# A change to a kernel

A Trainium2 kernel in Tile. Each change is traced through the code before it is run; then its result is given, and at the end why.

## The inputs

From the reference program:

~~~python
D_MODEL = 1024
BATCH = 1
SEQ = 1024
DEPTH = 1
EPS = 1e-6
NEG_INF = -1e30
Q_BLOCK = 128
MLA_HEADS = 8
MLA_NOPE = 64
MLA_ROPE = 32
MLA_V = 64
MLA_Q_RANK = 384
MLA_KV_RANK = 256
ROPE_THETA = 10000.0
NSA_HEADS = 8
NSA_KV_HEADS = 2
NSA_REP = NSA_HEADS // NSA_KV_HEADS
NSA_DH = 64
L_CMP = 32
D_CMP = 16
CMP_HID = 128
L_SEL = 64
N_SEL = 16
W_WIN = 512
D_MIX = MLA_HEADS * MLA_V + NSA_HEADS * NSA_DH
NSA_KV = NSA_KV_HEADS * NSA_DH
D_IN = MLA_Q_RANK + MLA_KV_RANK + MLA_ROPE + NSA_HEADS * NSA_DH + 6 * NSA_KV + 3 * NSA_HEADS
D_FF = 2816
CONV_W = 3
kernel_name = 'mla_nsa_hybrid_convffn'
_drawn_inputs = setup_inputs
def setup_inputs(seed: int = 0) -> dict:
    key = jax.random.key(seed)
    ks = jax.random.split(key, 20)
    f32 = jnp.float32
    L = DEPTH
    def nrm(k, shape, fan_in):
        return jax.random.normal(k, shape, f32) * (fan_in ** -0.5)
    def gain(k, shape):
        return 1.0 + 0.01 * jax.random.normal(k, shape, f32)
    return {
        'x': jax.random.normal(ks[0], (BATCH, SEQ, D_MODEL), f32),
        'attn_norm': gain(ks[1], (L, D_MODEL)),
        'w_in': nrm(ks[2], (L, D_MODEL, D_IN), D_MODEL),
        'q_norm': gain(ks[3], (L, MLA_Q_RANK)),
        'kv_norm': gain(ks[4], (L, MLA_KV_RANK)),
        'w_uq': nrm(ks[5], (L, MLA_Q_RANK, MLA_HEADS * (MLA_NOPE + MLA_ROPE)), MLA_Q_RANK),
        'w_ukv': nrm(ks[6], (L, MLA_KV_RANK, MLA_HEADS * (MLA_NOPE + MLA_V)), MLA_KV_RANK),
        'cmp_pos_k': 0.1 * jax.random.normal(ks[7], (L, L_CMP, NSA_DH), f32),
        'cmp_pos_v': 0.1 * jax.random.normal(ks[8], (L, L_CMP, NSA_DH), f32),
        'cmp_k_w1': nrm(ks[9], (L, L_CMP, NSA_DH, CMP_HID), L_CMP * NSA_DH),
        'cmp_k_w2': nrm(ks[10], (L, CMP_HID, NSA_DH), CMP_HID),
        'cmp_v_w1': nrm(ks[11], (L, L_CMP, NSA_DH, CMP_HID), L_CMP * NSA_DH),
        'cmp_v_w2': nrm(ks[12], (L, CMP_HID, NSA_DH), CMP_HID),
        'w_o': nrm(ks[13], (L, D_MIX, D_MODEL), D_MIX),
        'ffn_norm': gain(ks[14], (L, D_MODEL)),
        'w_up': nrm(ks[15], (L, D_MODEL, 2 * D_FF), D_MODEL),
        'conv_w': nrm(ks[16], (L, CONV_W, 2 * D_FF), CONV_W),
        'conv_b': 0.01 * jax.random.normal(ks[17], (L, 2 * D_FF), f32),
        'w_down': nrm(ks[18], (L, D_FF, D_MODEL), D_FF),
        'final_norm': gain(ks[19], (D_MODEL,)),
    }
def setup_inputs(seed=0):
    import zlib
    import numpy as np
    out = dict(_drawn_inputs(seed))
    spreads = {}
    factors = {'attn_norm': 8.0,
     'q_norm': 8.0,
     'kv_norm': 8.0,
     'cmp_pos_k': 8.0,
     'ffn_norm': 32.247,
     'conv_b': 32.195,
     'final_norm': 32.258,
     'cmp_pos_v': 8.0}
    for name, (base, spread) in spreads.items():
        noise = np.random.default_rng([zlib.crc32(name.encode()), seed]).standard_normal(out[name].shape)
        drawn = base * np.exp(spread * noise) if base else spread * noise
        out[name] = jnp.asarray(drawn.astype(out[name].dtype))
    for name, factor in factors.items():
        out[name] = (out[name] * factor).astype(out[name].dtype)
    return out
~~~

## The kernel

This version passes the check below. Lines that stand in the diff are not repeated here, as marked.

~~~python
from contextlib import ExitStack
import numpy as np
import concourse.bass as bass
import concourse.tile as tile
from concourse import mybir
from concourse._compat import with_exitstack
F32 = mybir.dt.float32
F32R = mybir.dt.float32r
AF = mybir.ActivationFunctionType
OP = mybir.AluOpType
AX = mybir.AxisListType.X
PSUM = bass.MemoryType.PSUM
DRAM = bass.MemoryType.DRAM
P = 128
T = 1024
DM = 1024
NQ = T // P
KD = DM // P
RANK_Q, RANK_KV = 384, 256
NF = 2816 // P
EPS = 1e-6
BIG = 1e30
TOP = 3e38
NCMP = 63
MLA_SCALE = 96 ** -0.5
SLOPES = [2.0 ** -(h + 1) for h in range(8)]
C_AN, C_QN, C_KVN, C_FN, C_ON = 0, 8, 11, 13, 21
C_CW, C_CB = 29, 29 + 3 * 2 * NF
C_PK = C_CB + 2 * NF
C_PV = C_PK + 32
# ... lines 31 to 38 stand in the diff
    sb = ctx.enter_context(tc.tile_pool(name="sb", bufs=1))
    ps = ctx.enter_context(tc.tile_pool(name="ps", bufs=1, space=PSUM))
    dr = ctx.enter_context(tc.tile_pool(name="dr", bufs=1, space=DRAM))
    uid = [0]
    def nm(s):
        uid[0] += 1
        return f"{s}{uid[0]}"
    def big(shape, dt=F32, name="s"):
        return sb.tile(shape, dt, name=nm(name), tag="s", bufs=NS)
    def half(shape, dt=F32, name="h"):
# ... lines 49 to 54 stand in the diff
        return ps.tile([P, 2, 512], F32, name=nm("A"), tag="A", bufs=2)
    def psB():
        return ps.tile([P, 512], F32, name=nm("B"), tag="B", bufs=4)
    mm = nc.tensor.matmul
    act = nc.scalar.activation
    dve = nc.vector
    pool = nc.gpsimd
    load = nc.sync.dma_start
    move = nc.sync.dma_start
    def f(t):
        return t.bitcast(F32)
    def sub(e, o, a, b):
        if e == "dve":
            dve.tensor_tensor(out=o, in0=a, in1=f(b), op=OP.subtract)
        else:
            pool.tensor_tensor(out=o, in0=a, in1=f(b), op=OP.subtract)
    def split(x, he="act", le="pool", new=big):
        hi, lo = new(list(x.shape), F32R, "hi"), new(list(x.shape), F32R, "lo")
        if he == "act":
            act(hi, x, AF.Copy)
        else:
            dve.tensor_copy(hi, x)
        sub(le, lo, x, hi)
        return hi, lo
    def split_g(x, g):
        hi, lo = big(list(x.shape), F32R, "hi"), big(list(x.shape), F32R, "lo")
        act(hi, x, AF.Copy, scale=g)
        dve.scalar_tensor_tensor(lo, x, g, f(hi), op0=OP.mult, op1=OP.subtract)
        return hi, lo
    prm = const([P, NPRM], name="prm")
    load(prm, io["prm"])
    ident = const([P, P], name="ident")
    load(ident, io["ident"])
    ones = const([P, P], name="ones")
    dve.memset(ones, 1.0)
    def col(c, n=1):
        return prm[:, c:c + n]
    def sumsq(acc, x, first):
        if first:
            act(acc, x, AF.Square)
            return
        s = big(list(x.shape), name="sq") if x.shape[-1] > 512 else half(list(x.shape), name="sq")
        act(s, x, AF.Square)
        pool.tensor_tensor(out=acc, in0=s, in1=acc, op=OP.add)
    def rms(rs, acc, n):
        nb = acc.shape[-1] // P
        cs = []
        for c in range(0, nb, 4):
            b = psB()
            for k in range(4):
                mm(b[:, k:k + 1], acc[:, (c + k) * P:(c + k + 1) * P], ones[:, 0:1], start=True, stop=True)
            v, t = small([P, 4], "rmv", 2), small([P, 4], "rmt", 2)
            r = small([P, 4], "rmr", 10)
            dve.tensor_scalar(v, b[:, :4], 1.0 / n, EPS, op0=OP.mult, op1=OP.add)
            act(t, v, AF.Sqrt)
            dve.reciprocal(r, t)
            dve.tensor_tensor(out=t, in0=r, in1=r, op=OP.mult)
            dve.tensor_tensor(out=t, in0=t, in1=v, op=OP.mult)
            dve.tensor_scalar(t, t, -0.5, 1.5, op0=OP.mult, op1=OP.add)
            dve.tensor_tensor(out=r, in0=r, in1=t, op=OP.mult)
            b = psB()
            for k in range(4):
                mm(b[:, k * P:(k + 1) * P], r[:, k:k + 1].to_broadcast([P, P]), ident, start=True, stop=True)
            dve.tensor_copy(rs[:, c * P:(c + 4) * P], b)
# ... lines 119 to 125 stand in the diff
    xh, xl = [], []
# ... lines 127 to 134 stand in the diff
        h, l = split_g(x, col(C_AN + k))
        xh.append(h)
        xl.append(l)
        sumsq(sq, x, k == 0)
    def mm3(outs, wh, wl, hs, ls, start, stop):
        n = len(outs)
        for c in range(n):
            mm(outs[c], wh, hs[c], start=start, stop=False)
            mm(outs[c], wh, ls[c], start=False, stop=False)
        for c in range(n):
            mm(outs[c], wl, hs[c], start=False, stop=stop)
# ... lines 146 to 152 stand in the diff
            dve.scalar_tensor_tensor(t[m, c * 512:(c + 1) * 512], outs[c], scale, rs[m, c * 512:(c + 1) * 512],
                                     op0=OP.mult, op1=OP.mult)
        return t
    groups = []
    for m in range(3):
        if m < 2:
            a = psA()
            groups.append([a[:, 0], a[:, 1]])
        else:
            groups.append([psB(), psB()])
    for k in range(KD):
        for m in range(3):
            wh, wl = first_w[m]
            mm3(groups[m], wh[:, k], wl[:, k], halves(xh[k]), halves(xl[k]), k == 0, k == KD - 1)
# ... lines 167 to 179 stand in the diff
    for c in range(2):
        s = slice(c * 512, (c + 1) * 512)
        dve.tensor_tensor(out=e1[0:24, s], in0=o[c][0:24], in1=rs_x[0:24, s], op=OP.mult)
# ... lines 183 to 205 stand in the diff
            rows = slice(64 * g, 64 * g + 64)
            for par in range(2):
                for j in range(2):
                    v = src[rows, :]
                    a = bass.AP(tensor=v.tensor, offset=v.offset + 16 * j + par, ap=[v.ap[0], [2, 8], [16, 63]])
                    pos = prm[rows, pos0 + 16 * par + 8 * j:pos0 + 16 * par + 8 * j + 8]
                    dve.tensor_tensor(out=bt[j][64 * par:64 * par + 64, :, g, :], in0=a,
                                      in1=pos[:, :, None].to_broadcast([64, 8, 63]), op=OP.add)
        b = psB()
# ... lines 215 to 221 stand in the diff
    vcb = const([P, P], name="vcb")
    pool.memset(kcb, 0.0)
    pool.memset(vcb, 0.0)
    hid, w2 = compress(kc_t, C_PK, "ck_w1", "ck_w2")
    b = psB()
    for g in range(2):
        mm(b[64 * g:64 * g + 64, :63], w2, hid[:, g], start=True, stop=True)
    for g in range(2):
        dve.tensor_copy(kcb[64 * g:64 * g + 64, 64 * g:64 * g + 63], b[64 * g:64 * g + 64, :63])
    hid, w2 = compress(vc_t, C_PV, "cv_w1", "cv_w2")
    b = psB()
    for g in range(2):
# ... lines 234 to 239 stand in the diff
            t = evac_scaled(dense_z(io["w_in"][m0 + i]), 1.0, rs_x, name=name)
            sumsq(acc, t, i == 0)
            ts.append(t)
        rs = big([P, T], name="rs" + name)
        rc = rms(rs, acc, rank)
# ... lines 245 to 250 stand in the diff
        return d
    def mask_into(d, op, lim):
        m = big(list(d.shape), name="m")
        pool.tensor_scalar(m, d, lim, BIG, op0=op, op1=OP.mult)
        pool.tensor_tensor(out=d, in0=d, in1=m, op=OP.add)
    d_sel = distance([P, T], [[-1, T]], T - P, "dsel", big)
    mask_into(d_sel, OP.is_lt, 0.0)
    d_win = distance([P, 640], [[-1, 640]], 512, "dwin", const)
    mask_into(d_win, OP.is_lt, 0.0)
    mask_into(d_win, OP.is_ge, 512.0)
    d_cmp = distance([P, NQ, 64], [[P, NQ], [-16, 64]], -31, "dcmp", const)
    mask_into(d_cmp, OP.is_lt, 0.0)
    ncopy = [0]
    def copy_out(o, b):
        ncopy[0] += 1
        if ncopy[0] % 2:
            act(o, b, AF.Copy)
        else:
            dve.tensor_copy(o, b)
    def soft_row(passes, n, d, scale, total):
        seg = 1 if n <= 512 else 2
        w = n // seg
        a = psA()
        for j, (lh, rh) in enumerate(passes):
            for s in range(seg):
                mm(a[:, s, :w], lh, rh[:, s * w:(s + 1) * w], start=j == 0, stop=j == len(passes) - 1)
        p = big([P, n], name="p")
        low = small([P, 1], "low", 8)
        dve.tensor_tensor_reduce(out=p.rearrange("p (a b) -> p a b", a=seg), in0=a[:, :seg, :w],
                                 in1=d.rearrange("p (a b) -> p a b", a=seg), scale=scale, scalar=TOP,
                                 op0=OP.add, op1=OP.min, accum_out=low)
        act(p, p, AF.Exp, bias=low, scale=-1.0, accum_out=total)
        return p
    class Unit:
        def __init__(self, rows, value, sink):
            self.rows, self.value, self.sink = rows, value, sink
            self.pt = {}
            self.nb = [r["n"] // P for r in rows]
        def scores(self, y):
            r = self.rows[y]
            r["p"] = soft_row(r["passes"], r["n"], r["d"], r["scale"], r["total"])
        def turn(self, y):
            x, z = divmod(y, 2)
            nb = self.nb[y]
            for q in range((nb + 3) // 4):
                n = min(4, nb - 4 * q)
                b = psB()
                for k in range(n):
                    nc.tensor.transpose(b[:, k * P:(k + 1) * P], self.rows[y]["p"][:, (4 * q + k) * P:(4 * q + k + 1) * P],
                                        ident)
                if (x, q) not in self.pt:
                    self.pt[x, q] = big([P, 4, 2, P], name="pt")
                copy_out(self.pt[x, q][:, :n, z, :], b[:, :n * P].rearrange("p (k c) -> p k c", k=n))
        def values(self):
            o = psB()
            last = max(self.nb)
            for k in range(last):
                for x in range(2):
                    z = 0 if k < self.nb[2 * x] else 1
# ... lines 310 to 317 stand in the diff
            u.turn(y)
            if y == 3:
                u.values()
        for item in units:
            if callable(item):
                todo.append(item)
                continue
            for y in range(4):
                item.scores(y)
                todo.append((item, y))
                while sum(not callable(t) for t in todo) > lag:
                    t = todo.pop(0)
# ... lines 330 to 367 stand in the diff
            low = small([P, 8], "lowc", 3)
            dve.tensor_reduce(out=low, in_=s, op=OP.min, axis=AX)
            pool.tensor_tensor(out=s, in0=s, in1=low[:, :, None].to_broadcast([P, 8, 64]), op=OP.subtract)
            pool.tensor_tensor(out=s, in0=s, in1=neg_slope[:, :, None].to_broadcast([P, 8, 64]), op=OP.mult)
            act(s, s, AF.Exp)
            dve.tensor_reduce(out=tot[:, 0:8].rearrange("p (g r) -> p r g", g=2), in_=s.rearrange("p (r g) n -> p r g n", r=4),
                              op=OP.add, axis=AX)
            b = psB()
            for r in range(4):
                nc.tensor.transpose(b[:, r * P:(r + 1) * P], s.rearrange("p (r g) n -> p r (g n)", r=4)[:, r], ident)
            t = half([P, 512], name="tc")
            copy_out(t, b)
            b = psB()
            mm(b, vcb, t, start=True, stop=True)
            copy_out(raw[0].rearrange("p r c -> p (r c)"), b)
        def rows(kd, d, kb, br, rp):
            n = (i + 1 - kb) * P
            out_ = []
# ... lines 386 to 392 stand in the diff
        def unit(kd, d, kb, br, rp, v0):
            def value(g, k):
                k += kb
                return vsw[k // 4][:, k % 4, v0 + 64 * g:v0 + 64 * g + 64]
            def sink(o):
                copy_out(raw[br][:, 2 * rp:2 * rp + 2, :].rearrange("p r c -> p (r c)"), o)
            return Unit(rows(kd, d, kb, br, rp), value, sink)
        def finish():
            b = psB()
            nc.tensor.transpose(b[:24, :P], tot, ident)
            r = small([24, P], "rn", 2)
            dve.tensor_tensor(out=r, in0=b[:24, :P], in1=e1[0:24, q], op=OP.mult)
            dve.reciprocal(r, r)
            if i == 0:
                dve.memset(r[0:8, 0:31], 0.0)
            scr = dr.tile([24, P], F32, name=nm("scr"))
            move(scr, r)
            acc = None
            for br in range(3):
                rb = half([P, 4, P], name="rb")
                for g in range(2):
                    move(rb[64 * g:64 * g + 64], bass.AP(tensor=scr.tensor, offset=scr.offset + (8 * br + 4 * g) * P,
                                                        ap=[[0, 64], [P, 4], [1, P]]))
                o = raw[br]
                pool.tensor_tensor(out=o, in0=o, in1=rb, op=OP.mult)
                if br:
                    pool.tensor_tensor(out=o, in0=o, in1=raw[br - 1], op=OP.add)
            move(spill_n[:, :, q], raw[2])
        kb = max(0, i - 4)
        us = [unit(ksd, d_sel, 0, 1, 0, 0), unit(ksd, d_sel, 0, 1, 1, 0),
              unit(kwd, d_win, kb, 2, 0, 128), unit(kwd, d_win, kb, 2, 1, 128)]
        return [us[0], compressed, us[1], us[2], us[3], finish]
# ... lines 425 to 522 stand in the diff
            rb = big([P, T], name="rbm")
            for a in range(2):
                move(rb[64 * a:64 * a + 64], bass.AP(tensor=scr.tensor, offset=scr.offset + a * T, ap=[[0, 64], [1, T]]))
# ... lines 526 to 543 stand in the diff
    for c in range(2):
        s = slice(c * 512, (c + 1) * 512)
        sq = half([P, 512], name="sq2")
        x2 = []
# ... lines 548 to 558 stand in the diff
            sumsq(sq, x, m == 0)
            x2.append(x)
        rs = half([P, 512], name="rs2")
        rms(rs, sq, DM)
        for m in range(KD):
            x = x2[m]
            dve.scalar_tensor_tensor(x, x, col(C_FN + m), rs, op0=OP.mult, op1=OP.mult)
            act(nh[m][:, s], x, AF.Copy)
            pool.tensor_tensor(out=nl[m][:, s], in0=x, in1=f(nh[m])[:, s], op=OP.subtract)
    hid_t = []
    def conv(a, m, o):
        a = a.rearrange("p a b -> p (a b)")
        w = [col(C_CW + j * 2 * NF + m) for j in range(3)]
        act(o, a, AF.Identity, bias=col(C_CB + m), scale=w[2])
        dve.scalar_tensor_tensor(o[:, 1:], a[:, :T - 1], w[1], o[:, 1:], op0=OP.mult, op1=OP.add)
        dve.scalar_tensor_tensor(o[:, 2:], a[:, :T - 2], w[0], o[:, 2:], op0=OP.mult, op1=OP.add)
# ... lines 575 to 581 stand in the diff
                for k in range(KD):
                    mm(a[:, c], wh[:, k], nh[k][:, s], start=k == 0, stop=False)
                    mm(a[:, c], wh[:, k], nl[k][:, s], start=False, stop=False)
                    mm(a[:, c], wl[:, k], nh[k][:, s], start=False, stop=k == KD - 1)
            o = big([P, T], name="hc")
            conv(a, j * NF + m, o)
            if j == 0:
# ... lines 589 to 603 stand in the diff
                mm(acc[m], wh[:, ms], al, start=False, stop=False)
                mm(acc[m], wl[:, ms], ah, start=False, stop=k == NF - 1)
# ... lines 606 to 612 stand in the diff
            hs.append(x)
        rs = half([P, 512], name="rs3")
        rms(rs, sq, DM)
        for m in range(KD):
            dve.scalar_tensor_tensor(hs[m], hs[m], col(C_ON + m), rs, op0=OP.mult, op1=OP.mult)
            move(out[m * P:(m + 1) * P, s], hs[m])
def layout(inputs):
    a = {k: np.asarray(v) for k, v in inputs.items()}
    f4 = np.float32
    def cols(v):
        return np.asarray(v, f4).reshape(-1, P).T
    d = {}
    d["xT"] = a["x"][0].T
    w = a["w_in"][0]
    offs = np.cumsum([0, 384, 256, 32, 512] + [128] * 6 + [24])
    cq, ckv, kr, qn, kc, vc, ks, vs, kw, vw, gt = [np.arange(offs[i], offs[i + 1]) for i in range(11)]
    tiles = [kc, vc, ks, kw]
    tiles += [np.concatenate([qn[64 * r:64 * r + 64], qn[64 * (4 + r):64 * (4 + r) + 64]]) for r in range(4)]
    tiles += [cq[128 * i:128 * i + 128] for i in range(3)] + [ckv[128 * i:128 * i + 128] for i in range(2)]
    def ktiles(m):
        return m.reshape(-1, P, m.shape[1]).transpose(1, 0, 2)
    d["w_in"] = np.stack([ktiles(w[:, t]) for t in tiles])
    gates = gt.reshape(8, 3).T.reshape(-1)
    gr = np.zeros((DM, 64), f4)
    gr[:, :24] = w[:, gates]
    gr[:, 32:] = w[:, kr]
    d["w_gr"] = ktiles(gr)
    d["w_v"] = ktiles(w[:, np.concatenate([vs, vw])])
    uq = a["w_uq"][0].reshape(RANK_Q, 8, 96)
    d["w_uq"] = np.concatenate([uq[:, :, :64].reshape(RANK_Q, 512), uq[:, :, 64:].reshape(RANK_Q, 256)], 1)
    ukv = a["w_ukv"][0].reshape(RANK_KV, 8, 128)
    d["w_ukv"] = np.concatenate([ukv[:, :, :64].reshape(RANK_KV, 512), ukv[:, :, 64:].reshape(RANK_KV, 512)], 1)
    for n in ("ck", "cv"):
        w1 = a[f"cmp_{n[1]}_w1"][0].reshape(16, 2, 64, 128)
        d[f"{n}_w1"] = w1.transpose(1, 2, 0, 3).reshape(P, 16, 128)
# ... lines 648 to 654 stand in the diff
    for c, n in ((C_AN, "attn_norm"), (C_QN, "q_norm"), (C_KVN, "kv_norm"), (C_FN, "ffn_norm"), (C_CB, "conv_b")):
        v = cols(a[n][0])
        prm[:, c:c + v.shape[1]] = v
    prm[:, C_ON:C_ON + KD] = cols(a["final_norm"])
    prm[:, C_CW:C_CB] = cols(a["conv_w"][0])
    for c, n in ((C_PK, "cmp_pos_k"), (C_PV, "cmp_pos_v")):
        v = a[n][0].reshape(16, 2, 64).transpose(2, 1, 0).reshape(64, 32)
        prm[:, c:c + 32] = np.concatenate([v, v])
    for r in range(4):
        prm[:64, C_QS + r] = -0.125 / SLOPES[r]
        prm[64:, C_QS + r] = -0.125 / SLOPES[4 + r]
        for g in range(2):
            prm[:, C_SL + 2 * r + g] = -SLOPES[4 * g + r]
    d["prm"] = prm
    d["ident"] = np.eye(P, dtype=f4)
    inv = f4(1.0) / f4(10000.0) ** (np.arange(0, 32, 2, dtype=f4) / f4(32))
    ang = np.arange(T, dtype=f4)[:, None] * inv[None, :]
    c, s = np.cos(ang).T, np.sin(ang).T
    d["rope"] = np.stack([np.tile(np.concatenate([c, c]), (4, 1)), np.tile(np.concatenate([-s, s]), (4, 1))], 1)
    return {k: np.ascontiguousarray(v, f4) for k, v in d.items()}
def kernel(**inputs):
    import concourse.bacc as bacc
    from concourse.bass_utils import run_bass_kernel_spmd
    arrays = layout(inputs)
    nc = bacc.Bacc("TRN2", target_bir_lowering=False, num_devices=1)
    io = {n: nc.dram_tensor(f"in_{n}", a.shape, F32, kind="ExternalInput").ap() for n, a in arrays.items()}
    out = nc.dram_tensor("out_t", (DM, T), F32, kind="ExternalOutput").ap()
    with tile.TileContext(nc) as tc:
        body(tc, io, out)
    r = run_bass_kernel_spmd(nc, [{f"in_{n}": a for n, a in arrays.items()}], core_ids=[0])
    return np.ascontiguousarray(r.results[0]["out_t"].T)[None]
~~~

## The check

Each version is built for the chip and then run in the instruction-level simulator with its race detector on. The run must end, and the outputs must be finite and agree with the reference within bounds. A version can fail by a data race, a semaphore race, a deadlock, NaN or inf, wrong values, a read of memory that it has not written, or a refusal by the build. The simulator fills memory that was never written with NaN and refuses most reads of bytes that still belong to an earlier tile. Tile gives a tile its slot at its first write; tiles of one tag take their slots in the order in which the code first writes them, while other ready work may be reordered; a deadlock over slots is found when the kernel is built.

## Change 1, to the kernel above

~~~diff
--- before.py
+++ after.py
@@ -31,8 +31,10 @@
 C_QS = C_PV + 32
 C_SL = C_QS + 4
 NPRM = C_SL + 8
-NS = 42
-NH = 12
+NS = 37
+NW = 3
+NT = 4
+NH = 10
 @with_exitstack
 def body(ctx: ExitStack, tc: tile.TileContext, io, out):
     nc = tc.nc
@@ -49,6 +51,8 @@
         return sb.tile(shape, dt, name=nm(name), tag="h", bufs=NH)
     def const(shape, dt=F32, name="c"):
         return sb.tile(shape, dt, name=name, bufs=1)
+    def wide(shape, dt=F32, name="wt"):
+        return sb.tile(shape, dt, name=nm(name), tag="wt", bufs=NT)
     def small(shape, tag, bufs, dt=F32):
         return sb.tile(shape, dt, name=nm(tag), tag=tag, bufs=bufs)
     def psA():
@@ -119,7 +123,7 @@
             cs += [r[:, k:k + 1] for k in range(4)]
         return cs
     def load_w(ap, shape):
-        w = big(shape, name="w")
+        w = sb.tile(shape, F32, name=nm("w"), tag="w", bufs=NW)
         load(w, ap)
         return w
     M_KC, M_VC, M_KS, M_KW, M_QN, M_CQ, M_CKV = 0, 1, 2, 3, 4, 8, 11
@@ -127,8 +131,7 @@
     sq = big([P, T], name="ssq")
     first_w = []
     for k in range(KD):
-        x = big([P, T], name="x")
-        load(x, io["xT"][k * P:(k + 1) * P])
+        x = load_w(io["xT"][k * P:(k + 1) * P], [P, T])
         if k == 0:
             for m in range(3):
                 first_w.append(split(load_w(io["w_in"][m], [P, KD, P]), le="pool" if m % 2 else "dve"))
@@ -146,7 +149,6 @@
     def halves(t):
         return [t[:, 0:512], t[:, 512:1024]]
     rs_x = big([P, T], name="rsx")
-    evs = {}
     def evac_scaled(outs, scale, rs, m=slice(0, P), name="z"):
         t = big([P, T], name=name)
         for c in range(2):
@@ -167,13 +169,16 @@
     rc_x = rms(rs_x, sq, DM)
     kc_t, vc_t, ks_t = [evac_scaled(groups[m], 1.0, rs_x) for m in range(3)]
     def dense_z(ap, mw=P, le="pool"):
-        wh, wl = split(load_w(ap, [P, KD, mw]), le=le)
+        wh, wl = split(load_w(ap, [P, KD, mw]), le=le, new=wide)
         a = psA()
         o = [a[:mw, 0], a[:mw, 1]]
         for k in range(KD):
             mm3(o, wh[:, k], wl[:, k], halves(xh[k]), halves(xl[k]), k == 0, k == KD - 1)
         return o
     kw_t = evac_scaled(dense_z(io["w_in"][M_KW]), 1.0, rs_x)
+    ksw_d = dr.tile([2, P, T], F32, name="kswd")
+    move(ksw_d[0], ks_t)
+    move(ksw_d[1], kw_t)
     o = dense_z(io["w_gr"], 64)
     e1 = big([P, T], name="gate")
     kr = big([P, T], name="kr")
@@ -183,23 +188,13 @@
         dve.tensor_tensor(out=kr[0:32, s], in0=o[c][32:64], in1=rs_x[32:64, s], op=OP.mult)
     act(e1[0:24], e1[0:24], AF.Exp, scale=-1.0)
     dve.tensor_scalar(e1[0:24], e1[0:24], 1.0, None, op0=OP.add)
-    qn_t = []
+    qn_d = dr.tile([P, 4, T], F32, name="qnd")
     for r in range(4):
-        qn_t.append(evac_scaled(dense_z(io["w_in"][M_QN + r]), col(C_QS + r), rs_x))
-    vsw = [big([P, 4, 256], name="vsw") for _ in range(2)]
-    wv = [split(load_w(io["w_v"][:, 4 * j:4 * j + 4], [P, 4, 256])) for j in range(2)]
-    for i in range(NQ):
-        b = psB()
-        s = slice(i * P, (i + 1) * P)
-        for k in range(KD):
-            vh, vl = wv[k // 4][0][:, k % 4], wv[k // 4][1][:, k % 4]
-            mm(b[:, :256], xh[k][:, s], vh, start=k == 0, stop=False)
-            mm(b[:, :256], xh[k][:, s], vl, start=False, stop=False)
-            mm(b[:, :256], xl[k][:, s], vh, start=False, stop=k == KD - 1)
-        act(vsw[i // 4][:, i % 4], b[:, :256], AF.Copy, scale=rc_x[i])
+        t = evac_scaled(dense_z(io["w_in"][M_QN + r]), col(C_QS + r), rs_x)
+        move(qn_d[:, r], t)
     def compress(src, pos0, w1n, w2n):
         w1 = [load_w(io[w1n][:, 8 * j:8 * j + 8], [P, 8, P]) for j in range(2)]
-        w2 = small([P, 64], "w2", 2)
+        w2 = half([P, 64], name="w2")
         load(w2, io[w2n])
         bt = [big([P, 8, 2, 63], name="bt") for _ in range(2)]
         for g in range(2):
@@ -215,7 +210,7 @@
         for j in range(16):
             mm(b[:, :126], w1[j // 8][:, j % 8], bt[j // 8][:, j % 8].rearrange("p g n -> p (g n)"),
                start=j == 0, stop=j == 15)
-        hid = small([P, 2, 63], "hid", 2)
+        hid = half([P, 2, 63], name="hid")
         act(hid.rearrange("p g n -> p (g n)"), b[:, :126], AF.Gelu_apprx_tanh)
         return hid, w2
     kcb = const([P, P], name="kcb")
@@ -234,6 +229,17 @@
         mm(b[64 * g:64 * g + 63, :64], hid[:, g], w2, start=True, stop=True)
     for g in range(2):
         dve.tensor_copy(vcb[64 * g:64 * g + 63, 64 * g:64 * g + 64], b[64 * g:64 * g + 63, :64])
+    vsw = [big([P, 4, 256], name="vsw") for _ in range(2)]
+    wv = [split(load_w(io["w_v"][:, 4 * j:4 * j + 4], [P, 4, 256])) for j in range(2)]
+    for i in range(NQ):
+        b = psB()
+        s = slice(i * P, (i + 1) * P)
+        for k in range(KD):
+            vh, vl = wv[k // 4][0][:, k % 4], wv[k // 4][1][:, k % 4]
+            mm(b[:, :256], xh[k][:, s], vh, start=k == 0, stop=False)
+            mm(b[:, :256], xh[k][:, s], vl, start=False, stop=False)
+            mm(b[:, :256], xl[k][:, s], vh, start=False, stop=k == KD - 1)
+        act(vsw[i // 4][:, i % 4], b[:, :256], AF.Copy, scale=rc_x[i])
     def latent(m0, n, gain, rank, name):
         ts, acc = [], big([P, T], name="acc")
         for i in range(n):
@@ -245,6 +251,54 @@
         return [split_g(t, col(gain + i)) for i, t in enumerate(ts)], rs, rc
     cq, rs_q, _ = latent(M_CQ, 3, C_QN, RANK_Q, "cq")
     ckv, rs_kv, rc_kv = latent(M_CKV, 2, C_KVN, RANK_KV, "ckv")
+    rope = [load_w(io["rope"][:, j], [P, T]) for j in range(2)]
+    def rotate(t, n):
+        w = big([P, T], name="sw")
+        dve.stream_shuffle(out=w[:n], in_=t[:n], mask=[(j + 16) % 32 for j in range(32)])
+        pool.tensor_tensor(out=t[:n], in0=t[:n], in1=rope[0][:n], op=OP.mult)
+        pool.tensor_tensor(out=w[:n], in0=w[:n], in1=rope[1][:n], op=OP.mult)
+        pool.tensor_tensor(out=t[:n], in0=t[:n], in1=w[:n], op=OP.add)
+    def split_rows(t, n):
+        h, l = big([P, T], F32R, "hi"), big([P, T], F32R, "lo")
+        act(h[:n], t[:n], AF.Copy)
+        dve.tensor_tensor(out=l[:n], in0=t[:n], in1=f(h)[:n], op=OP.subtract)
+        return h, l
+    def proj(w, m, xs, rs, scale, name):
+        a = psA()
+        o = [a[:, 0], a[:, 1]]
+        for k in range(len(xs)):
+            mm3(o, w[k][0][:, m * P:(m + 1) * P], w[k][1][:, m * P:(m + 1) * P], halves(xs[k][0]), halves(xs[k][1]),
+                k == 0, k == len(xs) - 1)
+        return evac_scaled(o, scale, rs, name=name)
+    q_d = dr.tile([8, 2, 96, T], F32, name="qd")
+    k_d = dr.tile([8, 2, 64, T], F32, name="kd")
+    kr_d = dr.tile([2, 32, T], F32, name="krd")
+    wuq = [split(load_w(io["w_uq"][k * P:(k + 1) * P], [P, 768]), le="dve") for k in range(3)]
+    wukv = [split(load_w(io["w_ukv"][k * P:(k + 1) * P], [P, 1024]), le="dve") for k in range(2)]
+    rotate(kr, 32)
+    for j, t in enumerate(split_rows(kr, 32)):
+        move(kr_d[j], f(t)[0:32])
+    for m in range(2):
+        t = proj(wuq, 4 + m, cq, rs_q, -MLA_SCALE, "qr")
+        rotate(t, P)
+        for j, t in enumerate(split_rows(t, P)):
+            for h in range(4):
+                move(q_d[4 * m + h, j, 64:96, :], f(t)[32 * h:32 * h + 32])
+    for m in range(4):
+        for w, xs, rs, sc, dst in ((wuq, cq, rs_q, -MLA_SCALE, q_d), (wukv, ckv, rs_kv, 1.0, k_d)):
+            t = proj(w, m, xs, rs, sc, "qk")
+            for j, t in enumerate(split_rows(t, P)):
+                for a in range(2):
+                    move(dst[2 * m + a, j, 0:64, :], f(t)[64 * a:64 * a + 64])
+    vm = [big([P, 2, 512], name="v") for _ in range(4)]
+    for i in range(NQ):
+        b = psB()
+        s = slice(i * P, (i + 1) * P)
+        for k in range(2):
+            mm(b, ckv[k][0][:, s], wukv[k][0][:, 512:1024], start=k == 0, stop=False)
+            mm(b, ckv[k][0][:, s], wukv[k][1][:, 512:1024], start=False, stop=False)
+            mm(b, ckv[k][1][:, s], wukv[k][0][:, 512:1024], start=False, stop=k == 1)
+        act(vm[i // 2][:, i % 2], b, AF.Copy, scale=rc_kv[i])
     def distance(shape, pattern, base, name, new):
         d = new(shape, name=name)
         pool.iota(d, pattern=pattern, base=base, channel_multiplier=1, allow_small_or_imprecise_dtypes=True)
@@ -310,8 +364,7 @@
                     mm(o[64 * x:64 * x + 64, z * P:2 * P], self.value(x, k), self.pt[x, k // 4][:, k % 4, z:, :],
                        start=k == 0, stop=k == last - 1, skip_group_check=True)
             self.sink(o[:, :2 * P])
-    queue = []
-    def run(units, lag=2, extra=None):
+    def run(units, lag=2):
         todo = []
         def step(t):
             u, y = t
@@ -330,38 +383,32 @@
                     t() if callable(t) else step(t)
         for t in todo:
             t() if callable(t) else step(t)
-    def dup(t):
-        h, l = split(t)
+    def dup(src):
         r = []
         for g in range(2):
-            two = []
-            for s in (h, l):
-                d = big([P, T], F32R, "kd")
-                for q in range(2):
-                    move(f(d)[64 * q:64 * q + 64], f(s)[64 * g:64 * g + 64])
-                two.append(d)
-            r.append(two)
+            t = sb.tile([P, T], F32, name=nm("kw"), tag="w", bufs=NW)
+            for q in range(2):
+                load(t[64 * q:64 * q + 64], src[64 * g:64 * g + 64])
+            r.append(split(t))
         return r
-    ksd = dup(ks_t)
-    kwd = dup(kw_t)
-    qs = [None] * 8
-    for r in range(4):
-        h, l = split(qn_t[r])
-        for g in range(2):
-            t = big([P, T], F32R, "qs")
-            move(f(t)[0:64], f(h)[64 * g:64 * g + 64])
-            move(f(t)[64:128], f(l)[64 * g:64 * g + 64])
-            qs[4 * g + r] = t
+    ksd, kwd = dup(ksw_d[0]), dup(ksw_d[1])
     spill_n = dr.tile([P, 4, T], F32, name="spill_n")
     neg_slope = col(C_SL, 8)
     def nsa_tile(i):
         q = slice(i * P, (i + 1) * P)
         tot = small([P, 24], "tot", 3)
         raw = [half([P, 4, P], name="raw") for _ in range(3)]
+        qn = half([P, 4, P], name="qn")
+        load(qn, qn_d[:, :, q])
+        qs = [half([P, 4, P], F32R, "qs") for _ in range(2)]
+        for g in range(2):
+            a, b = slice(64 * g, 64 * g + 64), slice(64 - 64 * g, 128 - 64 * g)
+            act(qs[g][a], qn[a], AF.Copy)
+            dve.tensor_tensor(out=qs[g][b], in0=qn[a], in1=f(qs[g])[a], op=OP.subtract)
         def compressed():
             b = psB()
             for r in range(4):
-                mm(b[:, r * P:(r + 1) * P], qn_t[r][:, q], kcb, start=True, stop=True)
+                mm(b[:, r * P:(r + 1) * P], qn[:, r], kcb, start=True, stop=True)
             s = half([P, 8, 64], name="sc")
             dve.tensor_tensor(out=s, in0=b.rearrange("p (h n) -> p h n", h=8),
                               in1=d_cmp[:, i:i + 1, :].to_broadcast([P, 8, 64]), op=OP.add)
@@ -386,7 +433,7 @@
             for g in range(2):
                 for r in (2 * rp, 2 * rp + 1):
                     h = 4 * g + r
-                    lh = qs[h][:, q]
+                    lh = qs[g][:, r]
                     out_.append(dict(passes=[(lh, kd[g][j][:, kb * P:]) for j in range(2)], n=n, d=d[:, d.shape[1] - n:],
                                      scale=SLOPES[h], total=tot[:, 8 * br + h:8 * br + h + 1]))
             return out_
@@ -425,98 +472,43 @@
     seq = []
     for i in range(NQ):
         seq += nsa_tile(i)
-    run(seq)
-    rope = [big([P, T], name="rope") for _ in range(2)]
-    for j in range(2):
-        load(rope[j], io["rope"][:, j])
-    def rotate(t, n):
-        w = big([P, T], name="sw")
-        dve.stream_shuffle(out=w[:n], in_=t[:n], mask=[(j + 16) % 32 for j in range(32)])
-        pool.tensor_tensor(out=t[:n], in0=t[:n], in1=rope[0][:n], op=OP.mult)
-        pool.tensor_tensor(out=w[:n], in0=w[:n], in1=rope[1][:n], op=OP.mult)
-        pool.tensor_tensor(out=t[:n], in0=t[:n], in1=w[:n], op=OP.add)
-    def split_rows(t, n):
-        h, l = big([P, T], F32R, "hi"), big([P, T], F32R, "lo")
-        act(h[:n], t[:n], AF.Copy)
-        dve.tensor_tensor(out=l[:n], in0=t[:n], in1=f(h)[:n], op=OP.subtract)
-        return h, l
-    rotate(kr, 32)
-    krs = split_rows(kr, 32)
     d_mla = big([P, T], name="dmla")
     pool.iota(d_mla, pattern=[[-1, T]], base=T - P, channel_multiplier=1, allow_small_or_imprecise_dtypes=True)
     pool.tensor_scalar(d_mla, d_mla, 0.0, BIG, op0=OP.is_lt, op1=OP.mult)
     spill_m = dr.tile([4, P, T], F32, name="spill_m")
-    def proj(w, xs, rs, scale, name):
-        a = psA()
-        o = [a[:, 0], a[:, 1]]
-        for k in range(len(xs)):
-            mm3(o, w[k][0], w[k][1], halves(xs[k][0]), halves(xs[k][1]), k == 0, k == len(xs) - 1)
-        return evac_scaled(o, scale, rs, name=name)
-    def piece(src, k0, c0, n):
-        w = half([P, n], name="wp")
-        load(w, src[k0 * P:(k0 + 1) * P, c0:c0 + n])
-        return split(w, new=half)
-    def q_rope(hh):
-        w = [piece(io["w_uq"], k, 512 + hh * P, P) for k in range(3)]
-        t = proj(w, cq, rs_q, -MLA_SCALE, "qr")
-        rotate(t, P)
-        return split_rows(t, P)
-    def values(hh):
-        v = [big([P, 4, 256], name="v") for _ in range(2)]
-        w = [piece(io["w_ukv"], k, 512 + hh * 256, 256) for k in range(2)]
-        for i in range(NQ):
-            b = psB()
-            s = slice(i * P, (i + 1) * P)
-            for k in range(2):
-                mm(b[:, :256], ckv[k][0][:, s], w[k][0], start=k == 0, stop=False)
-                mm(b[:, :256], ckv[k][0][:, s], w[k][1], start=False, stop=False)
-                mm(b[:, :256], ckv[k][1][:, s], w[k][0], start=False, stop=k == 1)
-            act(v[i // 4][:, i % 4], b[:, :256], AF.Copy, scale=rc_kv[i])
-        return v
-    def heads(p, qr):
-        qk = []
-        for src, n, xs, rs, sc, rot in ((io["w_uq"], 3, cq, rs_q, -MLA_SCALE, qr),
-                                        (io["w_ukv"], 2, ckv, rs_kv, 1.0, krs)):
-            w = [piece(src, k, p * P, P) for k in range(n)]
-            t = proj(w, xs, rs, sc, "qk")
-            parts = split(t, le="dve")
-            hs = []
-            for a in range(2):
-                two = []
-                for j in range(2):
-                    d = big([P, T], F32R, "qk")
-                    move(f(d)[0:64], f(parts[j])[64 * a:64 * a + 64])
-                    r0 = 32 * (2 * (p % 2) + a) if n == 3 else 0
-                    move(f(d)[64:96], f(rot[j])[r0:r0 + 32])
-                    two.append(d)
-                hs.append(two)
-            qk.append(hs)
-        return qk
-    def mla_pair(p, qk, v):
+    def mla_pair(p):
         tot = small([P, 2, NQ], "totm", 2)
         raw = big([P, T], name="rawm")
-        (qa, qb), (ka, kb) = qk
-        qq, kk = (qa, qb), (ka, kb)
-        def unit(j):
+        kk = []
+        for a in range(2):
+            two = [big([P, T], F32R, "kk") for _ in range(2)]
+            for j in range(2):
+                move(f(two[j])[0:64], k_d[2 * p + a, j])
+                move(f(two[j])[64:96], kr_d[j])
+            kk.append(two)
+        def unit(u):
+            qt = [[half([P, 2, P], F32R, "qt") for _ in range(2)] for _ in range(2)]
             rows = []
             for a in range(2):
+                for j in range(2):
+                    move(f(qt[a][j])[0:96].rearrange("p a b -> p (a b)"), q_d[2 * p + a, j, :, 2 * u * P:(2 * u + 2) * P])
                 for z in range(2):
-                    i = 2 * j + z
-                    q = slice(i * P, (i + 1) * P)
-                    (qh, ql), (kh, kl) = qq[a], kk[a]
+                    i = 2 * u + z
+                    qh, ql = qt[a][0][0:96, z], qt[a][1][0:96, z]
+                    kh, kl = kk[a]
                     n = (i + 1) * P
-                    rows.append(dict(passes=[(qh[0:96, q], kh[0:96]), (qh[0:96, q], kl[0:96]), (ql[0:96, q], kh[0:96])],
+                    rows.append(dict(passes=[(qh, kh[0:96]), (qh, kl[0:96]), (ql, kh[0:96])],
                                      n=n, d=d_mla[:, T - n:], scale=1.0, total=tot[:, a, i:i + 1]))
             def value(a, k):
-                c = (2 * (p % 2) + a) * 64
-                return v[k // 4][:, k % 4, c:c + 64]
+                c = (2 * p + a) * 64
+                return vm[k // 2][:, k % 2, c:c + 64]
             def sink(o):
-                copy_out(raw[:, 2 * j * P:(2 * j + 2) * P], o)
+                copy_out(raw[:, 2 * u * P:(2 * u + 2) * P], o)
             return Unit(rows, value, sink)
         def finish():
             b = psB()
             nc.tensor.transpose(b[:16, :P], tot.rearrange("p a i -> p (a i)"), ident)
-            r = small([16, P], "rm", 2)
+            r = small([16, P], "rn", 2)
             dve.reciprocal(r, b[:16, :P])
             scr = dr.tile([16, P], F32, name=nm("scm"))
             move(scr, r)
@@ -526,18 +518,13 @@
             pool.tensor_tensor(out=raw, in0=raw, in1=rb, op=OP.mult)
             move(spill_m[p], raw)
         return [unit(j) for j in range(4)] + [finish]
-    qr = v = None
-    seq = []
     for p in range(4):
-        if p % 2 == 0:
-            qr, v = q_rope(p // 2), values(p // 2)
-        run(mla_pair(p, heads(p, qr), v))
+        seq += mla_pair(p)
+    run(seq)
     x2_d = dr.tile([KD, P, T], F32, name="x2d")
-    wo, ot = [], []
+    ot = []
     for k in range(KD):
-        wo.append(split(load_w(io["w_o"][k * P:(k + 1) * P], [P, DM])))
-        t = big([P, T], name="ot")
-        load(t, spill_n[:, k - 4] if k >= 4 else spill_m[k])
+        t = load_w(spill_n[:, k - 4] if k >= 4 else spill_m[k], [P, T])
         ot.append(split(t, le="dve"))
     nh = [big([P, T], F32R, "nh") for _ in range(KD)]
     nl = [big([P, T], F32R, "nl") for _ in range(KD)]
@@ -548,11 +535,14 @@
         for m in range(KD):
             b = psB()
             ms = slice(m * P, (m + 1) * P)
+            wh, wl = split(load_w(io["w_o"][m], [P, KD, P]), new=wide)
             for k in range(KD):
-                mm(b, wo[k][0][:, ms], ot[k][0][:, s], start=k == 0, stop=False)
-                mm(b, wo[k][0][:, ms], ot[k][1][:, s], start=False, stop=False)
-                mm(b, wo[k][1][:, ms], ot[k][0][:, s], start=False, stop=k == KD - 1)
-            x = half([P, 512], name="x2")
+                mm(b, wh[:, k], ot[k][0][:, s], start=k == 0, stop=False)
+                mm(b, wh[:, k], ot[k][1][:, s], start=False, stop=False)
+                mm(b, wl[:, k], ot[k][0][:, s], start=False, stop=k == KD - 1)
+            if m % 2 == 0:
+                pair = big([P, 2, 512], name="x2")
+            x = pair[:, m % 2]
             load(x, io["xT"][ms, s])
             dve.tensor_tensor(out=x, in0=b, in1=x, op=OP.add)
             move(x2_d[m][:, s], x)
@@ -575,7 +565,7 @@
     for m in range(NF):
         pair = []
         for j in (0, 1):
-            wh, wl = split(load_w(io["w_up"][j * NF + m], [P, KD, P]))
+            wh, wl = split(load_w(io["w_up"][j * NF + m], [P, KD, P]), new=wide)
             a = psA()
             for c in range(2):
                 s = slice(c * 512, (c + 1) * 512)
@@ -589,15 +579,21 @@
                 act(o, o, AF.Silu)
             pair.append(o)
         g, u = pair
-        pool.tensor_tensor(out=g, in0=g, in1=u, op=OP.mult)
-        hid_t.append(g)
+        if m >= NF - 5:
+            hs = [half([P, 512], name="hid") for _ in range(2)]
+        else:
+            hs = halves(big([P, T], name="hid"))
+        for c in range(2):
+            s = slice(c * 512, (c + 1) * 512)
+            pool.tensor_tensor(out=hs[c], in0=g[:, s], in1=u[:, s], op=OP.mult)
+        hid_t.append(hs)
     for c in range(2):
         s = slice(c * 512, (c + 1) * 512)
         acc = [psA(), psA()]
         acc = [acc[0][:, 0], acc[0][:, 1], acc[1][:, 0], acc[1][:, 1]] + [psB() for _ in range(4)]
         for k in range(NF):
-            wh, wl = split(load_w(io["w_down"][k * P:(k + 1) * P], [P, DM]))
-            ah, al = split(hid_t[k][:, s], le="dve", new=half)
+            wh, wl = split(load_w(io["w_down"][k * P:(k + 1) * P], [P, DM]), new=wide)
+            ah, al = split(hid_t[k][c], le="dve", new=half)
             for m in range(KD):
                 ms = slice(m * P, (m + 1) * P)
                 mm(acc[m], wh[:, ms], ah, start=k == 0, stop=False)
@@ -606,7 +602,9 @@
         sq = half([P, 512], name="sq3")
         hs = []
         for m in range(KD):
-            x = half([P, 512], name="x3")
+            if m % 2 == 0:
+                pair = big([P, 2, 512], name="x3")
+            x = pair[:, m % 2]
             load(x, x2_d[m][:, s])
             dve.tensor_tensor(out=x, in0=acc[m], in1=x, op=OP.add)
             sumsq(sq, x, m == 0)
@@ -648,7 +646,8 @@
         d[f"{n}_w2"] = a[f"cmp_{n[1]}_w2"][0]
     wo = a["w_o"][0]
     nsa = wo[512:].reshape(8, 64, DM)
-    d["w_o"] = np.concatenate([wo[:512]] + [nsa[[r, 4 + r]].reshape(P, DM) for r in range(4)])
+    wo = np.concatenate([wo[:512]] + [nsa[[r, 4 + r]].reshape(P, DM) for r in range(4)])
+    d["w_o"] = np.stack([ktiles(wo[:, P * m:P * m + P]) for m in range(KD)])
     d["w_up"] = np.stack([ktiles(a["w_up"][0][:, P * m:P * m + P]) for m in range(2 * NF)])
     d["w_down"] = a["w_down"][0]
     prm = np.zeros((P, NPRM), f4)
~~~

### Trace

1. The hunks, in order.
- Constants: tag "s" goes from 42 to 37 slots, "h" from 12 to 10. New tags are "w" (3) and "wt" (4), with helper `wide`.
- `load_w` and the `xT` loads use "w", and `evs` is dropped.
- `dense_z` splits into "wt". `ks_t`, `kw_t` spill to `ksw_d`, and the four q tiles to `qn_d`.
- `vsw` moves behind `compress`. `w2` and `hid` move to "h".
- MLA projections move before NSA and write `q_d`, `k_d`, `kr_d` in DRAM. `vm` is four "s" tiles.
- `dup` loads duplicated rows through "w", then splits.
- `nsa_tile` loads `qn` and builds two `qs` tiles in "h".
- The middle `run(seq)` is removed. `mla_pair` builds `kk` in "s" and `qt` in "h", and one `run(seq)` follows all of them.
- `w_o` gets a tiled layout. `x2` and `x3` are paired in "s".
- FFN hidden tiles go to "s" for m < 17 and to "h" for the last five. The down loop still splits with `new=half`.

2. Space. The bulk tags take 37·4096 + 3·4096 + 4·4096 + 10·2048 = 200704 bytes.
- NPRM = 281, so `prm` is 1124 bytes, padded to 1152. `ident`, `ones`, `kcb`, `vcb` take 2048, `dwin` 2560 and `dcmp` 2048. Together 7808.
- Small tags at 32-byte steps: rmv 64, rmt 64, rmr 320, low 256, lowc 96, rn 1024, tot 288, totm 128. Together 2240.
- The sum is 210752. The Trainium skill's SBUF page gives about 208 KiB usable. By the printed tags it fits with about 2,100 bytes left.

3. Do the three "w" slots suffice? At k = 0, `x` holds one slot while three weights pass through the others, each freed by its split. `compress` holds two. Later `rope = [load_w(...) for j in range(2)]` holds two until the last `rotate`, and the five `wuq`/`wukv` loads pass one at a time through the third, each freed by its split into "s". This closes.

4. Does "s" fit before NSA? After `vsw` the live tiles are `xh`/`xl` 16, `rs_x`, `e1`, `kr` and `vsw` 2, so 21. The `cq` latent leaves 28. The `ckv` latent adds `acc`, two `ts` and a square (32), and at its splits at most 28 + 1 + 2 + 4 = 35. In the projection phase: 16 held, plus 10 weight splits, plus 4 temporaries, so 30. All are below 37.

5. Are the new operands and indices right? `q_d[4 * m + h, j, 64:96, :]` takes rows 32h; the old `r0 = 32 * (2 * (p % 2) + a)` names the same head, since 4(p//2) + 2(p%2) + a = 2p + a. `vm[k // 2][:, k % 2, c:c + 64]` with c = (2p + a)·64 covers columns 0 to 511 of the value block, as projected. For g = 1, `qs[1]` holds hi in rows 64 to 127 and lo in rows 0 to 63. Both halves of `kd` carry the same key, so the contraction still gives (hi + lo)·k. The DVE subtract reads `qn[a]` and `f(qs[g])[a]`, whose starts agree, so its two inputs share a start quadrant. The DRAM shapes also match: `qn_d[:, :, q]` is [128, 4, 128], and the q slice is [96, 256]. This closes.

6. When are the "h" tiles of `nsa_tile` written? The caller is:
`for i in range(NQ):`
`    seq += nsa_tile(i)`
The body runs `load(qn, qn_d[:, :, q])`, `act(qs[g][a], qn[a], AF.Copy)` and the DVE subtract directly, outside the deferred `compressed`, `unit` sinks and `finish`. The `raw` tiles are not written there. Each i therefore first-writes three "h" tiles: i = 0 gives 3, i = 1 gives 6, i = 2 gives 9. At i = 3, `qn` is the tenth and `qs[0]` is the eleventh. At i = 7 the count is 24, against 10 slots.

7. Can slots come back by running later work early? `qn` of tile 0 is last read by `mm(b[:, r * P:(r + 1) * P], qn[:, r], kcb, ...)` in `compressed`. That needs only a PSUM B slot, so it may run early and free one slot, which the eleventh tile takes. The twelfth, `qs[1]` of i = 3, needs another.

8. Can tile 0's `qs` be freed for it? They are read by every unit of tile 0: `us[0]` to `us[3]`.
- `us[0]` ends in `sink`, whose `copy_out(raw[br]...)` first-writes `raw`, an "h" tile. It comes after all 24 `qn`/`qs` writes in code order, so its `o` stays in one PSUM B slot.
- `compressed` next needs `s = half([P, 8, 64], name="sc")`, behind the same writes, so its `b` holds a second B slot. Its transposes of `s` into the next B tile cannot start.
- Turns of `us[1]` first-write B tiles after that one in order, so they wait. Their `pt` tiles in "s" wait too, and the `p` tiles later in the order wait behind them.
- Score matmuls of `us[2]` and `us[3]` therefore never run, and both `qs` tiles of i = 0 stay live. `qn` of i = 1 waits for its own `compressed`, farther on.
The cycle closes: `qs[1]` of i = 3 waits for a release, the releases wait for `sc` and `raw`, and those wait for `qs[1]` of i = 3 in the tag's order. No legal reordering breaks it.

9. Does MLA add to this? `return [unit(j) for j in range(4)] + [finish]` calls `unit` eagerly, and each call moves data into four `qt` half tiles: 16 per pair, 64 in all. With the middle `run(seq)` gone, these too precede every consumer. That makes 88 "h" first writes of query tiles before `run(seq)`. The sixteen `kk` tiles in "s" are also written up front. With `e1`, `vsw` 2, `vm` 4, `d_sel`, the `dup` splits 8 and `d_mla` they come to 33 of 37, leaving four for `p`, `pt` and MLA's `raw` and `rb`, which is also tight.

10. The FFN tail. For m >= 17, `hs = [half([P, 512], name="hid") for _ in range(2)]` holds 5·2 = 10 "h" tiles, which is every slot. The down loop at k = 0 runs `split(hid_t[k][c], le="dve", new=half)` and needs two more. The ten are first read at k = 17, and their c = 1 halves only in the second pass. The accumulators `acc[m]` carry the k order, and `ah` of k = 0 must be written before `ah` of k = 17. This is a second, independent slot cycle.

11. Other places. `w_o` as `np.stack([ktiles(...)])` matches `io["w_o"][m]` with shape [128, 8, 128]. `wide` holds two tiles per weight in four slots. `x2` pairs are read under the same names until the norm. Nothing here fails sooner.

12. Weighing. Step 8 is certain on every schedule and is met first: 24 eager first writes in a 10-slot tag whose releases depend on later tiles of that tag. Steps 9 and 10 give the same kind of failure independently. No illegal operand was found, and the printed space fits. The forecast is a slot deadlock found when the kernel is built.

Verdict before the run: it deadlocks (chance of passing: 3 in 100).

### Result

The version deadlocked.

~~~text
DeadlockException: Deadlock detected!
Tile qs303_1934 (needed by I-1937, InstActivation from kernel.py::406) is waiting for a slot of tag 'h' of pool 'sb' (bufs=10); all of that tag's slots are held by qn287_1907, qn294_1919, qn301_1931, qs281_1897, qs282_1898, qs288_1909, qs289_1910, qs295_1921, qs296_1922, qs302_1933.
Tile A466_2290 (needed by I-2291, InstMatmult from kernel.py::330) is waiting for a slot of tag 'A' of pool 'ps' (bufs=2); all of that tag's slots are held by A457_2269, A461_2279.
If the tiles on a line above must be live at the same time, raise bufs= for their tag or give some of them another tag.
  line 681, in kernel: with tile.TileContext(nc) as tc:
~~~

## Trying a fix

Steps 6 to 8 found this: `qs303` is tile 3's second `qs`, blocked by ten eager `qn`/`qs` tiles on "h" (bufs=10); the "A" wait is downstream. Query tiles must be created on demand, including step 9's `qt`; step 10's `ah`/`al` need slots outside "h".

~~~diff
--- before.py
+++ after.py
@@ -470,7 +470,4 @@
               unit(kwd, d_win, kb, 2, 0, 128), unit(kwd, d_win, kb, 2, 1, 128)]
         return [us[0], compressed, us[1], us[2], us[3], finish]
-    seq = []
-    for i in range(NQ):
-        seq += nsa_tile(i)
     d_mla = big([P, T], name="dmla")
     pool.iota(d_mla, pattern=[[-1, T]], base=T - P, channel_multiplier=1, allow_small_or_imprecise_dtypes=True)
@@ -518,8 +515,13 @@
             pool.tensor_tensor(out=raw, in0=raw, in1=rb, op=OP.mult)
             move(spill_m[p], raw)
-        return [unit(j) for j in range(4)] + [finish]
-    for p in range(4):
-        seq += mla_pair(p)
-    run(seq)
+        for j in range(4):
+            yield unit(j)
+        yield finish
+    def items():
+        for i in range(NQ):
+            yield from nsa_tile(i)
+        for p in range(4):
+            yield from mla_pair(p)
+    run(items())
     x2_d = dr.tile([KD, P, T], F32, name="x2d")
     ot = []
@@ -594,5 +596,5 @@
         for k in range(NF):
             wh, wl = split(load_w(io["w_down"][k * P:(k + 1) * P], [P, DM]), new=wide)
-            ah, al = split(hid_t[k][c], le="dve", new=half)
+            ah, al = split(hid_t[k][c], le="dve")
             for m in range(KD):
                 ms = slice(m * P, (m + 1) * P)
~~~

`run` now pulls one item at a time, so query writes follow the previous item's scores. In code order "h" holds about 8 live tiles at the MLA boundary: three `raw`, four `qt`, one `rb`. In the down loop "s" holds 17 hidden tiles, two splits and later four `x3` pairs, under 37. Tile sizes do not grow. Tight spots are 36 of 37 around `nh`/`nl`, the ten hidden halves that fill "h", and SBUF's spare bytes, about 2,100; a hidden race or value fault remains possible. Chance of passing: 82 in 100.

The patched version passed the check.

The run confirms that the patched version passes as a whole, though it was not run on a chip. No run tested the `qt` or `ah`/`al` edit alone. The patch cures the order cycle, giving up building all query tiles before `run`. The cause's "must be created on demand" is too strong: a tag that no deferred item writes would also remove their cycle, at `qs` as at `qt`. That `ah`/`al` need slots outside "h" is too strong as well: fewer hidden halves in "h" would also leave them two.

## Why change 1 failed

The rule that decides the case is the check's: tiles of one tag are first written in code order, so a deferred `sc` or `raw` cannot pass query tiles written while the list is built. Before the change, `qs` came from tag "s" and was built once before `run`, and `compressed` read the standing `qn_t`; no query tile shared "h" with the deferred work.

On a chip. The build stops while the instructions are being ordered, so no program exists and nothing reaches a chip.

The trace in hindsight. Steps 6 to 8 decided it.

Step 8 has one false clause: "Score matmuls of `us[2]` and `us[3]` therefore never run". Counting `nm` calls, A461 is the first row of `us[2]` and holds a slot, so its scores had begun; the block starts at its second row, A466. The cycle stands.

Step 9's tightness in "s" does not arise in the patched version, which writes a pair's four `kk` tiles only when `run` reaches that pair.

Step 10's cycle was never reached in a run. The patched version lacks it, because `split(hid_t[k][c], le="dve")` now uses "s".

To carry over. When tile writes run while a work list is being built and their readers are deferred, count the first writes per tag before the list runs against the tag's slots, and check whether the deferred readers need later tiles of that same tag, directly or by waiting behind tiles of other tags.
